# Two-layer trunk of retention, convolution and gated feed-forward phases

A Trainium2 kernel in Tile, and a series of changes to it. Each change is traced through the code, then its result is given.

The kernel runs two layers over 512 sequence positions and 32 short-step positions, with activations kept feature-major in two halves of 272 columns. Each weight row of a plain job is loaded on the SP queue into a `raw` tile, cut into an F32R high part by ScalarE and a low part by VectorE or Pool (`whi` and `wlo`, five slots each), and used in three matmuls per k tile and half. A `Pair` replaces two full products by seven half-size products over sums of weight blocks. PE and SP keep program order while Tile places semaphores and slots; `ps` and `give` hand out the PSUM banks. At a phase boundary `play` sorts a script of events by planned time and keeps DVE, Activation and Pool in that order as well.

## The inputs

The reference program's inputs, by name, type and shape:

~~~text
x_prompt: float32 [1, 512, 1024]
x_sample: float32 [8, 4, 1024]
state_ret: float32 [2, 8, 4, 128, 256]
state_conv: float32 [2, 8, 2, 1024]
norms: float32 [2, 6, 1024]
w_ffn1_up: float32 [2, 1024, 5632]
w_ffn1_down: float32 [2, 2816, 1024]
w_in: float32 [2, 1024, 8192]
conv_w: float32 [2, 3, 1024]
w_ret_out: float32 [2, 1024, 1024]
w_conv_out: float32 [2, 1024, 1024]
w_o: float32 [2, 1024, 1024]
w_ffn2_up: float32 [2, 1024, 5632]
w_ffn2_down: float32 [2, 2816, 1024]
~~~

## The kernel

This version passes the check below. Parts that the changes do not touch are left out, as marked.

~~~python
import math
from contextlib import ExitStack
import numpy as np
import concourse.bass as bass
import concourse.tile as tile
from concourse import mybir
F32 = mybir.dt.float32
F32R = mybir.dt.float32r
AF = mybir.ActivationFunctionType
ALU = mybir.AluOpType
DM = 1024
SEQ = 512
DEPTH = 2
NB = 8
TS = 4
NS = NB * TS
NT = SEQ + NS
HALF = NT // 2
PAST = 4096
NH = 4
DQK = 128
DV = 256
DFF = 2816
P = 128
KT = DM // P
FT = DFF // P
PARTS = [(0, 5), (5, 10), (10, 15), (15, 22)]
PLAIN_PARTS = 1
BUILD_AT = (6, 9, 11, 13)
EPS = 1e-6
QK_SCALE = DQK ** -0.5
C_COS, C_SIN, C_XI, C_DM = 0, 544, 1088, 1600
C_ID, C_SEL = 2112, 2240
C_ZETA, C_ZS, C_MS, C_MB, C_NEG = 2368, 2372, 2388, 2516, 2524
C_END = 2528
I_Q, I_K, I_V, I_G, I_BG, I_CG, I_XC, I_GR, I_GC = 0, 4, 8, 16, 24, 32, 40, 48, 56
RAW_BUFS = 3
HL_BUFS = 5
LOOK = 4
U_BUFS = 54
T_BUFS = 12
TAIL = 5
HEAD = 5
RSTD_AT = 5
WARM = 10
MM = 0.1157
STEP = 1.2
CHAIN_A = 3.2
LAST_B = 1.2
ONES_B = 3.3
CHAIN_B = 3.9
SUM_LAG = 3.0
URGENT = 300
def log_gammas():
    lin = np.linspace(math.log(1.0 / 32), math.log(1.0 / 512), NH, dtype=np.float32)
    gam = np.float32(1.0) - np.exp(lin.astype(np.float64)).astype(np.float32)
    return np.log(gam.astype(np.float64)).astype(np.float32)
def f32exp(x):
    return np.exp(x.astype(np.float32).astype(np.float64)).astype(np.float32)
def constant_table():
# ... lines 61 to 63 left out
    pos = np.concatenate([np.arange(SEQ), np.tile(PAST + np.arange(TS), NB)]).astype(np.float32)
    ang = (pos[:, None] * inv[None, :].astype(np.float32)).astype(np.float32).astype(np.float64)
    cos, sin = np.cos(ang).astype(np.float32).T, np.sin(ang).astype(np.float32).T
    c[:half, C_COS:C_COS + NT] = cos
# ... lines 68 to 72 left out
    for h in range(NH):
        c[:, C_XI + h * P:C_XI + (h + 1) * P] = f32exp((idx + 1) * lg[h])[None, :]
        diff = idx[None, :] - idx[:, None]
        c[:, C_DM + h * P:C_DM + (h + 1) * P] = np.where(diff >= 0, f32exp(np.maximum(diff, 0) * lg[h]), 0)
        c[:, C_ZETA + h] = f32exp((P - 1 - idx) * lg[h])
        c[:, C_ZS + h * TS:C_ZS + (h + 1) * TS] = f32exp((TS - 1 - idx[:TS]) * lg[h])[None, :]
        row, col = np.arange(P) % NS, np.arange(NS)
        d = (col[None, :] % TS - row[:, None] % TS).astype(np.float32)
        same = (col[None, :] // TS == row[:, None] // TS) & (d >= 0)
        c[:, C_MS + h * NS:C_MS + (h + 1) * NS] = np.where(same, f32exp(np.maximum(d, 0) * lg[h]), 0)
    c[:, C_ID:C_ID + P] = np.eye(P)
# ... lines 84 to 90 left out
class Job:
    def __init__(self, w, mv, evac, before=None, after=None):
        self.w, self.mv, self.evac, self.before, self.after = w, mv, evac, before, after
class Pair:
    def __init__(self, w1, w2, ops, first, rest, after=None):
        self.w1, self.w2, self.ops, self.first, self.rest, self.after = w1, w2, ops, first, rest, after
class Trunk:
    def __init__(self, ctx, tc, a):
        self.tc, self.nc, self.a = tc, tc.nc, a
        self.cp = ctx.enter_context(tc.tile_pool(name="const", bufs=1))
        self.up = ctx.enter_context(tc.tile_pool(name="act", bufs=U_BUFS))
        self.tp = ctx.enter_context(tc.tile_pool(name="tmp", bufs=T_BUFS))
        self.wp = ctx.enter_context(tc.tile_pool(name="wts", bufs=1))
        self.pp = ctx.enter_context(tc.tile_pool(name="psum", bufs=1, space=bass.MemoryType.PSUM))
        self.uid = 0
        self.jobs = []
        self.banks = self.pp.tile([P, 8 * 512], F32, tag="banks", name="banks")
        self.dp = ctx.enter_context(tc.tile_pool(name="dram", bufs=1, space=bass.MemoryType.DRAM))
        self.xd = self.dp.tile([KT, P, NT], F32, tag="xd", name="xd")
        self.turn, self.given, self.taken = 0, {}, []
        self.of_mix(False)
        self.steps, self.loads = [], []
        self.n_loaded = self.n_stepped = self.n_freed = 0
        self.last_step, self.load_of = {}, {}
        self.raw, self.hl = {}, {}
        self.side = []
        self.clock = 0.0
    def name(self, s):
        self.uid += 1
        return f"{s}_{self.uid}"
    def u(self, s, dt=F32, shape=None):
        return self.up.tile(shape or [P, NT], dt, tag="u", name=self.name(s))
    def t(self, s, dt=F32):
        return self.tp.tile([P, HALF], dt, tag="t", name=self.name(s))
    def of_mix(self, mix):
        n = 5 if mix else 6
        self.mm_banks, self.misc_banks = range(n), range(n, 8)
    def ps(self, n=1):
        at = [b for b in self.mm_banks[::n] if all(self.given.get(c, 0) is not None for c in range(b, b + n))]
        b = min(at, key=lambda b: max(self.given.get(c, 0) for c in range(b, b + n)))
        for c in range(b, b + n):
            self.given[c] = None
        ps = self.banks[:, 512 * b:512 * (b + n)]
        self.taken.append((ps, range(b, b + n)))
        return ps
    def give(self, ps):
        k = next(k for k, (p, _) in enumerate(self.taken) if p is ps)
        self.uid += 1
        for c in self.taken.pop(k)[1]:
            self.given[c] = self.uid
    def misc(self):
        self.turn += 1
        b = self.misc_banks[self.turn % len(self.misc_banks)]
        assert self.given.get(b, 0) is not None
        return self.banks[:, 512 * b:512 * (b + 1)]
    def c(self, at, n, rows=P):
        return self.const[:rows, at - C_ID:at - C_ID + n]
    def hs(self, half):
        return slice(half * HALF, (half + 1) * HALF)
    def plan(self):
        for i, j in enumerate(self.jobs):
            if isinstance(j, Pair):
                a, s, b = self.to_load(j.w1), self.to_load((j.w1, j.w2)), self.to_load(j.w2)
                self.steps += [(i, fn) for fn in self.pair_steps(i, a, s, b)]
            else:
                self.load_of[i] = a = self.to_load(j.w)
                self.steps.append((i, lambda i=i, a=a: self.prep_hi(i, a)(self.nc.vector)))
            self.last_step[i] = len(self.steps)
    def to_load(self, w):
        self.loads.append(w)
        return len(self.loads) - 1
    def load(self, upto):
        while self.n_loaded < min(upto, len(self.loads)):
            w = self.loads[self.n_loaded]
            if isinstance(w, tuple):
                self.raw[self.n_loaded] = (self.load_sums(*w), 1024)
                self.n_loaded += 1
                continue
            n = w.shape[1]
            r = self.wp.tile([P, 1024], F32, tag="raw", bufs=RAW_BUFS, name=self.name("raw"))
            self.nc.sync.dma_start(out=r[:, :n], in_=w)
            self.raw[self.n_loaded] = (r, n)
            self.n_loaded += 1
    def load_sums(self, w1, w2):
        s = self.wp.tile([P, 1024], F32, tag="s13", bufs=1, name=self.name("s13"))
        self.nc.sync.dma_start(out=s[:, :512], in_=w1[:, :512])
        self.nc.sync.dma_start(out=s[:, 512:], in_=w2[:, 512:])
        self.nc.gpsimd.dma_start(out=s.rearrange("p (b c) -> p b c", b=2),
                                 in_=w2[:, :512].unsqueeze(1).to_broadcast([P, 2, 512]), accum_op=ALU.add)
        return s
    def loaded(self, a):
        self.load(a + 1)
        return self.raw[a]
    def freed(self, a):
        del self.raw[a]
        self.n_freed += 1
        self.load(self.n_freed + RAW_BUFS + 1)
    def parts_of_weights(self, n=1024, tag="w", bufs=HL_BUFS):
        return [self.wp.tile([P, n], F32R, tag=tag + x, bufs=bufs, name=self.name(tag + x)) for x in ("hi", "lo")]
    def prep_hi(self, i, a):
        r, n = self.loaded(a)
        hi, lo = self.parts_of_weights()
        self.nc.scalar.activation(out=hi[:, :n], in_=r[:, :n], func=AF.Copy)
        self.hl[i] = (hi, lo)
        def prep_lo(eng):
            eng.tensor_tensor(out=lo[:, :n], in0=r[:, :n], in1=hi[:, :n].bitcast(F32), op=ALU.subtract)
            self.freed(a)
        return prep_lo
    def cut(self, hl, r):
        hi, lo = hl
        self.nc.scalar.activation(out=hi, in_=r, func=AF.Copy)
        self.nc.vector.tensor_tensor(out=lo, in0=r, in1=hi.bitcast(F32), op=ALU.subtract)
        return hl
    def pair_steps(self, i, a, s13, b):
        nc, d = self.nc, {}
        hl = self.hl[i] = {}
        H = slice(0, 512), slice(512, 1024)
        def s_a():
            hl["A"] = self.cut(self.parts_of_weights(), self.loaded(a)[0])
        def s_24():
            ra, s1 = self.raw[a][0], self.loaded(s13)[0][:, H[1]]
            s = d["24"] = self.wp.tile([P, 1024], F32, tag="s24", bufs=1, name=self.name("s24"))
            nc.vector.tensor_tensor(out=s[:, H[0]], in0=s1, in1=ra[:, H[0]], op=ALU.add)
            nc.vector.tensor_tensor(out=s[:, H[1]], in0=s[:, H[0]], in1=ra[:, H[1]], op=ALU.add)
            self.freed(a)
        def c_24():
            hl["24"] = self.cut(self.parts_of_weights(), d.pop("24"))
        def c_13():
            hl["13"] = self.cut(self.parts_of_weights(), self.raw[s13][0])
            self.freed(s13)
        def c_22():
            hl["22"] = self.cut(self.parts_of_weights(512, "v", 1), self.loaded(b)[0][:, H[1]])
            self.freed(b)
        return [s_a, s_24, c_24, c_13, c_22]
    def step_on(self, n, upto=10 ** 6):
        while n > 0 and self.n_stepped < len(self.steps) and self.steps[self.n_stepped][0] < upto:
            i, fn = self.steps[self.n_stepped]
            self.n_stepped += 1
            fn()
            n -= 1
    def prep(self, upto):
        if upto > 0:
            self.step_on(self.last_step[min(upto, len(self.jobs)) - 1] - self.n_stepped)
    def prep_plain(self, upto, plain):
        while self.n_stepped < len(self.steps) and self.steps[self.n_stepped][0] < upto:
            pair = isinstance(self.jobs[self.steps[self.n_stepped][0]], Pair)
            if pair and plain == 0:
                return
            plain -= pair
            self.step_on(1)
    def mm(self, ps, w, x, start, stop, again=False):
        self.nc.tensor.matmul(out=ps[:, :HALF], lhsT=w, rhs=x, start=start, stop=stop, skip_group_check=again)
    def step(self, i, k, nk, mv, banks):
        hi, lo = self.hl[i]
        ks = slice(k * P, (k + 1) * P)
        xh, xl = mv
        for half, ps in banks:
            self.mm(ps, hi[:, ks], xh[:, self.hs(half)], k == 0, False)
            self.mm(ps, hi[:, ks], xl[:, self.hs(half)], False, False)
        for half, ps in banks:
            self.mm(ps, lo[:, ks], xh[:, self.hs(half)], False, k == nk - 1)
        self.clock += 3 * len(banks) * 0.1157
    def run(self, i):
        j = self.jobs[i]
        if isinstance(j, Pair):
            self.run_pair(i, j)
            return
        self.prep(i + 1)
        self.prep_plain(i + 1 + LOOK, 2)
        if j.before:
            j.before()
        mv = j.mv()
        banks = [(0, self.ps()), (1, self.ps())]
        for k, m in enumerate(mv):
            self.step(i, k, len(mv), m, banks)
            self.tick()
        for half, ps in banks:
            self.evac(j, half, ps)
        if j.after:
            j.after()
    def run_pair(self, i, j):
        nc = self.nc
        self.prep(i + 1)
        ahead = i + (2 if isinstance(self.jobs[i + 1], Pair) else 1 + LOOK)
        hl, ops = self.hl[i], j.ops()
        X, YZ = self.ps(), self.ps(2)
        Y, Z = YZ[:, :512], YZ[:, 512:]
        yz = YZ.rearrange("p (b t) -> p b t", b=2)[:, :, :HALF]
        st = self.tp.tile([P, 3, HALF], F32, tag="st", bufs=2, name=self.name("st"))
        V = nc.vector
        def product(w, at, o, ps, start):
            hi, lo = hl[w]
            for k in range(KT // 2):
                ks = slice(at + k * P, at + (k + 1) * P)
                xh, xl = ops[o][k]
                self.mm(ps, hi[:, ks], xh, start and k == 0, False, not start)
                self.mm(ps, hi[:, ks], xl, False, False, not start)
                self.mm(ps, lo[:, ks], xh, False, k == KT // 2 - 1, not start)
        product("A", 0, "B11", X, True)
        nc.scalar.activation(out=st[:, 0], in_=X[:, :HALF], func=AF.Copy)
        self.step_on(1, ahead)
        product("24", 0, "T2", Y, True)
        product("13", 512, "T1", Z, True)
        V.tensor_tensor(out=st[:, 1:3], in0=yz, in1=st[:, 0:1].to_broadcast([P, 2, HALF]), op=ALU.add)
        self.step_on(1, ahead)
        product("A", 512, "B21", X, False)
        j.first(X[:, :HALF])
        self.step_on(1, ahead)
        product("13", 0, "T3", Y, False)
        V.tensor_tensor(out=st[:, 2], in0=Y[:, :HALF], in1=st[:, 2], op=ALU.add)
        self.step_on(1, ahead)
        product("24", 512, "B22", Z, False)
        self.step_on(1, ahead)
        product("22", 0, "T4", Y, False)
        V.tensor_tensor(out=st[:, 0:2], in0=yz, in1=st[:, 0:2], op=ALU.add)
        self.give(X)
        self.give(YZ)
        j.rest(st)
        self.step_on(1, ahead)
        self.clock += 84 * MM
        if j.after:
            j.after()
    def evac(self, j, half, ps):
        rest = j.evac(half, ps)
        self.give(ps)
        if rest:
            rest()
    def tick(self, drain=False):
        while self.side and (drain or self.clock >= self.side[0][0]):
            self.side.pop(0)[1]()
    def square_sum(self, acc, half, src, f, later=None):
        nc = self.nc
        if f == 0:
            nc.scalar.activation(out=acc[:, self.hs(half)], in_=src, func=AF.Square)
# ... lines 325 to 328 left out
        if f < KT - 1:
            nc.gpsimd.tensor_tensor(out=a, in0=a, in1=q, op=ALU.add)
            return
        def last():
            nc.vector.scalar_tensor_tensor(out=a, in0=q, scalar=EPS * DM / P, in1=a, op0=ALU.add, op1=ALU.add)
        if later is None:
            last()
        else:
            later.append(last)
    def urgent(self):
        return self.tc.high_priority(offset=URGENT)
    def parts(self, acc):
        hi, lo = self.t("ah", F32R), self.t("al", F32R)
        self.nc.scalar.activation(out=hi, in_=acc, func=AF.Copy)
        self.nc.vector.tensor_tensor(out=lo, in0=acc, in1=hi.bitcast(F32), op=ALU.subtract)
        return hi, lo
    def over_features(self, ps, terms, start=True, stop=True):
        for n, x in enumerate(terms):
            ones = self.ones_r if x.dtype == F32R else self.ones
            self.nc.tensor.matmul(out=ps[:, :HALF], lhsT=ones, rhs=x, start=start and n == 0,
                                  stop=stop and n == len(terms) - 1)
            self.clock += MM if x.dtype == F32R else 4 * MM
    def rstd(self, terms, half, out, d, ps=None):
        nc = self.nc
        if ps is None:
            ps = self.misc()
            self.over_features(ps, terms)
        y, q = self.t("y0"), self.t("yq")
        with self.urgent():
            nc.scalar.activation(out=y, in_=ps[:, :HALF], func=AF.Abs_reciprocal_sqrt, scale=1.0 / d)
            nc.vector.scalar_tensor_tensor(out=q, in0=ps[:, :HALF], scalar=-0.5 / d, in1=y, op0=ALU.mult, op1=ALU.mult)
            nc.vector.tensor_tensor(out=q, in0=q, in1=y, op=ALU.mult)
            nc.vector.scalar_tensor_tensor(out=out[:, self.hs(half)], in0=q, scalar=1.5, in1=y, op0=ALU.add, op1=ALU.mult)
    def split(self, hi, lo, x, sl):
        self.nc.scalar.activation(out=hi[:, sl], in_=x[:, sl], func=AF.Copy)
        self.nc.vector.tensor_tensor(out=lo[:, sl], in0=x[:, sl], in1=hi[:, sl].bitcast(F32), op=ALU.subtract)
    def gain(self, l, n, f):
        return self.par[:, (l * 6 + n) * KT + f:(l * 6 + n) * KT + f + 1]
    def ffn_jobs(self, ph):
# ... lines 368 to 371 left out
        ph["y"] = {}
        for pi, (p0, p1) in enumerate(PARTS):
            hh = {}
            def pair(i, hh=hh):
                st = {}
                def mv():
                    return list(zip(ph["xh"], ph["xl"]))
                def ev_gate(half, ps):
                    g = st[half] = self.t("sg")
                    nc.vector.tensor_tensor(out=g, in0=ps[:, :HALF], in1=ph["r"][:, self.hs(half)], op=ALU.mult)
                    return lambda: nc.scalar.activation(out=g, in_=g, func=AF.Silu)
                def ev_up(half, ps):
                    if half == 0:
                        hh[i] = (self.u("hh", F32R), self.u("hl", F32R))
                    s = self.hs(half)
                    t = self.t("tu")
                    nc.vector.tensor_tensor(out=t, in0=ps[:, :HALF], in1=ph["r"][:, s], op=ALU.mult)
                    hi, lo = hh[i]
                    def rest():
                        nc.vector.tensor_tensor(out=t, in0=t, in1=st[half], op=ALU.mult)
                        nc.scalar.activation(out=hi[:, s], in_=t, func=AF.Copy)
                        nc.vector.tensor_tensor(out=lo[:, s], in0=t, in1=hi[:, s].bitcast(F32), op=ALU.subtract)
                    return rest
                return [Job(up[l, n, i], mv, ev_gate), Job(up[l, n, FT + i], mv, ev_up)]
            def fast(i, hh=hh):
                st = {}
                def first(c11):
                    st["g"] = self.u("g")
                    nc.scalar.activation(out=st["g"][:, :HALF], in_=c11, func=AF.Silu)
                def rest(c):
                    g = st.pop("g")
                    hi, lo = hh[i] = (self.u("hh", F32R), self.u("hl", F32R))
                    nc.scalar.activation(out=g[:, HALF:], in_=c[:, 1], func=AF.Silu)
                    g2 = g.rearrange("p (b t) -> p b t", b=2)
                    nc.vector.scalar_tensor_tensor(out=g2, in0=c[:, 0:3:2], scalar=-1.0, in1=g2,
                                                   op0=ALU.mult, op1=ALU.mult)
                    nc.scalar.activation(out=hi, in_=g, func=AF.Copy)
                    nc.vector.tensor_tensor(out=lo, in0=g, in1=hi.bitcast(F32), op=ALU.subtract)
# ... lines 410 to 414 left out
                def mv():
                    return [hh[i] for i in range(p0, p1)]
                def ev(half, ps):
                    s = self.hs(half)
                    if pi == 0:
                        if half == 0:
                            ph["y"][m] = self.u("y")
                        nc.scalar.activation(out=ph["y"][m][:, s], in_=ps[:, :HALF], func=AF.Copy)
                    else:
                        y = ph["y"][m][:, s]
                        nc.vector.tensor_tensor(out=y, in0=ps[:, :HALF], in1=y, op=ALU.add)
                        if last:
                            self.y_stats(ph, m, half)
# ... lines 428 to 433 left out
    def build_ops(self, ph, k):
        nc, V, l = self.nc, self.nc.vector, ph["l"]
        A, B = self.hs(0), self.hs(1)
# ... lines 437 to 456 left out
    def spill(self, f):
        if self.x_changed:
            self.nc.gpsimd.dma_start(out=self.xd[f], in_=self.x[f])
    def fill(self):
        self.x = [self.u("x") for _ in range(KT)]
        for f in range(KT):
            self.nc.gpsimd.dma_start(out=self.x[f], in_=self.xd[f] if self.x_changed else self.a["x"][f])
# ... lines 464 to 475 left out
    def mix_jobs(self, ph):
# ... lines 477 to 483 left out
        def mv():
            return list(zip(ph["xh"], ph["xl"]))
# ... lines 486 to 497 left out
            def ev_q(half, ps):
                if half == 0:
                    st["q"] = self.u("q")
                rot(half, ps, st["q"], 1.0)
            def ev_k(half, ps):
                if half == 0:
                    st["k"] = self.u("k")
                rot(half, ps, st["k"], QK_SCALE)
            def ev_v(e):
                def ev(half, ps):
                    if half == 0:
                        st["v"][e] = self.u("v")
                    s = self.hs(half)
                    nc.vector.tensor_tensor(out=st["v"][e][:, s], in0=ps[:, :HALF], in1=ph["r"][:, s], op=ALU.mult)
                return ev
            def ev_g(e):
                def ev(half, ps):
                    if half == 0:
                        st["sg"][e] = self.u("sg")
                    s = self.hs(half)
                    g = st["sg"][e][:, s]
                    nc.vector.tensor_tensor(out=g, in0=ps[:, :HALF], in1=ph["r"][:, s], op=ALU.mult)
                    nc.scalar.activation(out=g, in_=g, func=AF.Silu)
                return ev
            def go():
                self.retention(ph, st)
# ... lines 524 to 526 left out
        def conv(f):
            st = {}
            def ev_cg(half, ps):
                t = st[half] = self.t("cg")
                nc.vector.tensor_tensor(out=t, in0=ps[:, :HALF], in1=ph["r2"][:, self.hs(half)], op=ALU.mult)
            def ev_xc(half, ps):
                if half == 0:
                    A = st["A"] = self.u("A")
                    S = st["S"] = self.tp.tile([P, NB, 6], F32, tag="as", bufs=2, name=self.name("as"))
                    nc.gpsimd.memset(A[:, 0:2], 0.0)
                    nc.gpsimd.tensor_copy(S[:, :, 0:2], ph["sc"][:, f])
                A, S = st["A"], st["S"]
# ... lines 539 to 567 left out
        def split_bz(f):
            bzhl[f] = (self.u("bh", F32R), self.u("bl", F32R))
            self.split(*bzhl[f], bz.pop(f), slice(0, NT))
        def split_ret(f):
            rhl[f] = (self.u("rh", F32R), self.u("rl", F32R))
            self.split(*rhl[f], ret.pop(f), slice(0, NT))
        def out_pair(m, wi, wo, hl, last):
            st = {}
            def ev_gate(half, ps):
# ... lines 577 to 597 left out
        def square_r():
            ph["r2"] = self.u("r2")
            nc.gpsimd.tensor_tensor(out=ph["r2"], in0=ph["r"], in1=ph["r"], op=ALU.mult)
        def ready_ret():
            self.tick(drain=True)
            for f in range(KT):
                split_ret(f)
        def ready_conv():
            for f in range(3):
                split_bz(f)
        def ready_merged():
            for m in range(3, KT - 1):
                mhl[m] = (self.u("mh", F32R), self.u("ml", F32R))
                self.split(*mhl[m], rm.pop(m), slice(0, NT))
        def wo(m):
            def ev(half, ps):
                if half == 0:
                    ph["y"][m] = self.u("y")
                nc.scalar.activation(out=ph["y"][m][:, self.hs(half)], in_=ps[:, :HALF], func=AF.Copy)
                self.y_stats(ph, m, half)
            return Job(a["w_o"][l, m], lambda: [mhl[f] for f in range(KT)], ev)
        def out_states():
            nc.gpsimd.dma_start(out=a["conv_out"][l], in_=ph["cs"])
# ... lines 621 to 640 left out
    def mix_start(self, ph):
# ... lines 642 to 646 left out
        ph["sc"] = self.tp.tile([P, KT, NB, 2], F32, tag="sc", bufs=1, name=self.name("sc"))
        ph["cs"] = self.tp.tile([P, KT, 18], F32, tag="cs", bufs=1, name=self.name("cs"))
        nc.gpsimd.dma_start(out=ph["sc"], in_=self.a["state_conv"][l])
    def mix_tables(self, ph, half):
        nc, s = self.nc, self.hs(half)
        r = ph["r"][:, s]
        for t in (ph["cosr"][:, s], ph["sinr"][:, s]):
            nc.vector.tensor_tensor(out=t, in0=r, in1=t, op=ALU.mult)
    def retention(self, ph, st):
# ... lines 656 to 661 left out
        S = slice(SEQ, NT)
        d = {}
        def bj(ap):
            return ap.rearrange("p (b j) -> p b j", j=TS)
        def every_b(ap):
            return ap.unsqueeze(1).to_broadcast([P, NB, TS])
        xi, dm = ph["xi"][:, h * P:(h + 1) * P], ph["dm"][:, h * P:(h + 1) * P]
        kz, qx = self.tp.tile([P, NS], F32, tag="s", bufs=4, name=self.name("kz")), None
# ... lines 670 to 682 left out
        qx = self.tp.tile([P, NS], F32, tag="s", bufs=4, name=self.name("qx"))
# ... lines 684 to 687 left out
        def load_state(g):
            s0 = d["s0", g] = self.u("s0", F32, [P, 2, DV])
            nc.gpsimd.dma_start(out=s0, in_=a["state_ret"][l, 2 * g:2 * g + 2, h].rearrange("b d e -> d b e"))
        def split_state(g):
            hi, lo = d["hl", g] = self.u("s0h", F32R, [P, 2, DV]), self.u("s0l", F32R, [P, 2, DV])
            nc.scalar.activation(out=hi, in_=d["s0", g], func=AF.Copy)
            nc.vector.tensor_tensor(out=lo, in0=d["s0", g], in1=hi.bitcast(F32), op=ALU.subtract)
# ... lines 695 to 706 left out
        def k_masks(i):
            kb4 = d["kb", i] = self.u("kb", F32R, [P, 4, P])
            nc.vector.tensor_tensor(out=kb4, in0=d["kps"][:, 0:P].unsqueeze(1).to_broadcast([P, 4, P]),
                                    in1=self.c(C_MB + 4 * i, 4).unsqueeze(2).to_broadcast([P, 4, P]), op=ALU.mult)
        def s_scores():
# ... lines 712 to 714 left out
            sm = self.tp.tile([P, NS], F32, tag="s", bufs=4, name=self.name("sm"))
            sh = self.tp.tile([P, NS], F32R, tag="s", bufs=4, name=self.name("sh"))
# ... lines 717 to 752 left out
        def p_tk():
            ps = self.misc()
            for c in range(4):
                nc.tensor.transpose(ps[:, c * P:(c + 1) * P], k[:, c * P:(c + 1) * P], ident)
            self.clock += 0.44
            d["kn"] = self.u("kn")
            nc.scalar.activation(out=d["kn"][:, :SEQ], in_=ps, func=AF.Copy, scale=self.c(C_ZETA + h, 1))
# ... lines 760 to 782 left out
        def vn(c, e0, e1):
            at = (c % 2) * DV
            return d["vn", c // 2][:, at + e0:at + e1]
        def state(c):
            return d["S", (c - 1) // 2][:, ((c - 1) % 2) * DV:((c - 1) % 2 + 1) * DV]
# ... lines 788 to 841 left out
        self.side += [(at + t, fn) for t, fn in (
# ... lines 843 to 845 left out
            (24.0, lambda: p_out(0)), (26.5, lambda: p_out(1)), (29.0, s_out), (34.0, h_norm))]
        self.side.sort(key=lambda task: task[0])
    def run_part(self, i, half, ps, k0=0, k1=KT):
        mv = self.jobs[i].mv()
        for k in range(k0, min(k1, len(mv))):
            self.step(i, k, len(mv), mv[k], [(half, ps)])
    def gpost(self, ph, f):
        at = (ph["l"] * 3 + ph["pre"] // 2) * KT + f
        return self.gp[:, at:at + 1]
    def pre_tiles(self, nxt):
        nxt["acc"], nxt["r"] = self.u("acc"), self.u("r")
        nxt["xh"] = [self.u("xh", F32R) for _ in range(KT)]
        nxt["xl"] = [self.u("xl", F32R) for _ in range(KT)]
    def pre_hi(self, nxt, f, half):
        s = self.hs(half)
        self.nc.scalar.activation(out=nxt["xh"][f][:, s], in_=self.x[f][:, s], func=AF.Copy,
                                  scale=self.gain(nxt["l"], nxt["pre"], f))
    def pre_lo(self, nxt, f, half):
        s = self.hs(half)
        self.nc.vector.scalar_tensor_tensor(
            out=nxt["xl"][f][:, s], in0=self.x[f][:, s], scalar=self.gain(nxt["l"], nxt["pre"], f),
            in1=nxt["xh"][f][:, s].bitcast(F32), op0=ALU.mult, op1=ALU.subtract)
    def pre_sum(self, nxt, f, half, later=None):
        self.square_sum(nxt["acc"], half, self.x[f][:, self.hs(half)], f, later)
    def chain(self, ev, at, ph, nxt, half):
        nc, s = self.nc, self.hs(half)
        ts = {}
        step = STEP if nxt else 0.8
        def scale(f):
            t = ts[f] = self.t("yg")
            nc.vector.scalar_tensor_tensor(out=t, in0=ph["y"][f][:, s], scalar=self.gpost(ph, f), in1=ph["ry"][:, s],
                                           op0=ALU.mult, op1=ALU.mult)
        def add(f):
            x = self.x[f][:, s]
            nc.vector.tensor_tensor(out=x, in0=x, in1=ts.pop(f), op=ALU.add)
            if nxt is None:
                nc.sync.dma_start(out=self.a["y"][f, :, s], in_=x)
        for f in range(KT):
            t = at + step * f
            ev(t, lambda f=f: scale(f))
            ev(t + step + 0.4, lambda f=f: add(f))
            if nxt is not None:
                ev(t + step + 0.8, lambda f=f: self.pre_hi(nxt, f, half))
                ev(t + 2 * step + 0.8, lambda f=f: self.pre_lo(nxt, f, half))
                ev(t + step + (1.2 if half else SUM_LAG), lambda f=f: self.pre_sum(nxt, f, half))
    def finish(self, ev, ph, d):
        nc, s = self.nc, self.hs(1)
        ts = {}
        ps = self.misc()
        def gain(f):
            t = ts[f] = self.t("yg")
            nc.scalar.activation(out=t, in_=ph["y"][f][:, s], func=AF.Copy, scale=self.gpost(ph, f))
        def norm():
            self.over_features(ps, [ph["sq"]], start=False)
            self.rstd(None, 1, ph["ry"], DM, ps)
        def mult(f, eng):
            eng.tensor_tensor(out=ts[f], in0=ts[f], in1=ph["ry"][:, s], op=ALU.mult)
        def add(f, eng):
            x = self.x[f][:, s]
            eng.tensor_tensor(out=x, in0=x, in1=ts[f], op=ALU.add)
        def store(f0, f1):
            for f in range(f0, f1):
                nc.sync.dma_start(out=self.a["y"][f, :, s], in_=self.x[f][:, s])
        V, G = nc.vector, nc.gpsimd
        ev(0.05, lambda: self.over_features(ps, [ph["yacc"][:, s]], stop=False))
        for f in range(KT):
            ev(0.2 if f == KT - 1 else 0.06 - d * max(0, 2 - f), lambda f=f: gain(f))
        ev(0.3, norm)
        for eng, tiles, cost in ((V, (0, 1, 2, 6, 7), 0.7), (G, (3, 4, 5), 1.45)):
            for n, f in enumerate(tiles):
                ev(1.0 + cost * n, lambda f=f, eng=eng: mult(f, eng))
                ev(1.0 + cost * (n + 1) + 0.01, lambda f=f, eng=eng: add(f, V if f == 5 else eng))
        for f0, f1, at in ((0, 2, 2.5), (2, 3, 3.2), (3, 5, 4.2), (5, 8, 6.0)):
            ev(at, lambda f0=f0, f1=f1: store(f0, f1))
    def head_part(self, ev, at, nxt, i0, half):
        banks = []
        d = KT * 3 * MM
        def step(k):
            if not banks:
                banks.extend(self.ps() for _ in range(3))
            for n in range(3):
                self.step(i0 + n, k, KT, (nxt["xh"][k], nxt["xl"][k]), [(half, banks[n])])
        def part(n):
            banks.append(self.ps())
            self.run_part(i0 + n, half, banks[n])
        for k in range(KT):
            ev(at + k * d / KT * 3, lambda k=k: step(k))
        for n in range(3, HEAD):
            ev(at + n * d, lambda n=n: part(n))
        return banks
    def boundary(self, ph, nxt, i):
        nc, script = self.nc, []
        def ev(t, fn):
            script.append((t, len(script), fn))
        self.fill()
        self.x_changed = True
        mvs = [self.jobs[i + n].mv() for n in range(TAIL)]
        d = len(mvs[0]) * 3 * MM
        tb = -d * TAIL
        banks = {}
        self.prep(i + TAIL)
        self.tc.keep_in_program_order(nc.scalar.preload_act_table(AF.Abs_reciprocal_sqrt))
        ph["ry"] = self.u("ry")
        def part(n, half):
            banks[n, half] = self.ps()
            self.run_part(i + n, half, banks[n, half], 0, RSTD_AT if (n, half) == (0, 1) else KT)
        def between():
            self.rstd([ph["yacc"][:, self.hs(0)]], 0, ph["ry"], DM)
            self.run_part(i, 1, banks[0, 1], RSTD_AT)
        for half in range(2):
            at = -d * TAIL * (2 - half)
            for n in range(TAIL):
                ev(at + d * n, lambda n=n, half=half: part(n, half))
                ev(at + d * (n + 1) + 0.1, lambda n=n, half=half: self.evac(self.jobs[i + n], half, banks[n, half]))
        ev(tb + RSTD_AT * 3 * MM, between)
        if nxt is not None:
            self.pre_tiles(nxt)
            ev(-0.001, lambda: self.of_mix(nxt["kind"] == "mix"))
        self.chain(ev, tb + CHAIN_A, ph, nxt, 0)
        if nxt is None:
            self.finish(ev, ph, d)
        else:
            ev(LAST_B, lambda: ph["last"].pop()())
            ev(ONES_B, lambda: self.rstd([ph["yacc"][:, self.hs(1)]], 1, ph["ry"], DM))
            self.chain(ev, CHAIN_B, ph, nxt, 1)
            V, G = nc.vector, nc.gpsimd
            self.head_script(ev, nxt, i + TAIL)
            for hi, lo, eng in ((tb + d + 0.9, tb + d + 1.9, G), (tb + 2 * d + 0.9, tb + 2 * d + 1.9, G),
                                (tb + 3 * d + 2, -0.5, V), (tb + 4 * d + 2, 7.0, V), (6.0, 7.0, G), (20.0, 21.0, G)):
                self.later_prep(ev, hi, lo, eng)
        self.play(script)
        if nxt is not None:
            self.head_rest(nxt, i + TAIL)
    def play(self, script):
        E = mybir.EngineType
        with self.tc.manual_schedule(engines={E.DVE, E.Activation, E.Pool}):
            for _, _, fn in sorted(script, key=lambda e: e[:2]):
                fn()
    def n_stepped_job(self):
        i = self.steps[self.n_stepped][0]
        self.n_stepped += 1
        return i, self.load_of[i]
    def later_prep(self, ev, hi, lo, eng):
        d = []
        def first():
            i, a = self.n_stepped_job()
            d.append(self.prep_hi(i, a))
        ev(hi, first)
        ev(lo, lambda: d[0](eng))
    def head_script(self, ev, nxt, i0, ones_a=3):
        nc = self.nc
        d = KT * 3 * MM
        if nxt["kind"] == "mix":
            self.mix_start(nxt)
        banks, out = [], [{}, {}]
        banks.append(self.head_part(ev, 0.0, nxt, i0, 0))
        def copy(n, half):
            t = out[half][n] = self.t("out")
            nc.scalar.activation(out=t, in_=banks[half][n][:, :HALF], func=AF.Copy)
            self.give(banks[half][n])
        todo = []
        def rest(half):
            first = (3, 4) if nxt["kind"] == "mix" else ()
            for n in (*first, *(n for n in range(HEAD) if n not in first)):
                if n == 0 and first:
                    self.mix_tables(nxt, half)
                todo.append(self.jobs[i0 + n].evac(half, out[half].get(n, banks[half][n])))
                if n not in out[half]:
                    self.give(banks[half][n])
            if half == 1:
                for fn in todo:
                    if fn:
                        fn()
        ev(ones_a * d + 0.5, lambda: self.rstd([nxt["acc"][:, self.hs(0)]], 0, nxt["r"], DM))
        banks.append(self.head_part(ev, HEAD * d, nxt, i0, 1))
        ev((HEAD + 3) * d + 0.5, lambda: self.rstd([nxt["acc"][:, self.hs(1)]], 1, nxt["r"], DM))
        for half in range(2):
            for n in range(3):
                ev((HEAD * half + 3) * d + 0.1 + 0.3 * n, lambda n=n, half=half: copy(n, half))
        ev((ones_a + 2) * d + 2.5, lambda: rest(0))
        nxt["rest"] = lambda: rest(1)
    def head_rest(self, nxt, i0):
        nxt["rest"]()
        if nxt["kind"] == "mix":
            for f in range(KT):
                self.spill(f)
    def begin(self, ph):
        nc, a = self.nc, self.a
        script = []
        def ev(t, fn):
            script.append((t, len(script), fn))
        nc.scalar.preload_act_table(AF.Abs_reciprocal_sqrt)
        nc.sync.dma_start(out=self.par, in_=a["norms"])
        self.x = [self.u("x") for _ in range(KT)]
        raw = [self.wp.tile([P, 1024], F32, tag="raw", bufs=RAW_BUFS, name=self.name("raw")) for _ in range(3)]
        hl = self.hl
        for n in range(3):
            hl[n] = self.parts_of_weights()
        self.pre_tiles(ph)
        A, B = self.hs(0), self.hs(1)
        def load_x(f0, f1, s):
            for f in range(f0, f1):
                nc.sync.dma_start(out=self.x[f][:, s], in_=a["x"][f, :, s])
        def load_w(n, g):
            nc.sync.dma_start(out=raw[n][:, 512 * g:512 * g + 512], in_=self.jobs[n].w[:, 512 * g:512 * g + 512])
        load_x(0, 2, A)
        for n in range(3):
# ... lines 1053 to 1057 left out
        load_x(0, 4, B)
        self.n_loaded = self.n_stepped = self.n_freed = 3
        def w_hi(n, g):
            ks = slice(512 * g, 512 * g + 512)
            nc.scalar.activation(out=hl[n][0][:, ks], in_=raw[n][:, ks], func=AF.Copy)
        def w_lo(n, g):
            ks = slice(512 * g, 512 * g + 512)
            nc.vector.tensor_tensor(out=hl[n][1][:, ks], in0=raw[n][:, ks], in1=hl[n][0][:, ks].bitcast(F32),
                                    op=ALU.subtract)
        def x(f, half):
            self.pre_hi(ph, f, half)
            self.pre_lo(ph, f, half)
        def w(n, g):
            w_hi(n, g)
            w_lo(n, g)
        t = -9.0
        for fn in (lambda: x(0, 0), lambda: w(0, 0), lambda: w(1, 0), lambda: w(2, 0), lambda: x(1, 0), lambda: x(2, 0),
                   lambda: x(3, 0), lambda: x(4, 0), lambda: w(0, 1), lambda: w(1, 1), lambda: w(2, 1),
                   lambda: x(5, 0), lambda: x(6, 0), lambda: x(7, 0)):
            ev(t, fn)
            t += 0.1
        def more():
            self.load(5)
            load_x(4, 8, B)
            self.load(6)
            for n in range(4):
                self.pre_sum(ph, n, 0)
# ... lines 1085 to 1091 left out
            self.pre_sum(ph, 7, 0)
        def sums():
            for n in range(KT):
                self.pre_sum(ph, n, 1, later)
        later = []
        ev(-1.0, more)
        ev(KT * 9 * MM + 1.0, sums)
        ev(KT * 3 * MM * HEAD + 3.0, lambda: later[0]())
        self.head_script(ev, ph, 0, HEAD)
# ... lines 1101 to 1111 left out
    def trunk(self):
# ... lines 1113 to 1116 left out
        self.const = self.cp.tile([P, C_END - C_ID], F32, tag="ct", name="ct")
        self.par = self.cp.tile([P, DEPTH * 6 * KT], F32, tag="par", name="par")
        self.cw = self.cp.tile([P, DEPTH * 3 * KT], F32, tag="cw", name="cw")
        self.gp = self.cp.tile([P, DEPTH * 3 * KT], F32, tag="gp", name="gp")
        self.qm = self.cp.tile([P, NB * (P + TS)], F32R, tag="qm", name="qm")
        self.l1 = self.cp.tile([P, P], F32R, tag="l1", name="l1")
        self.ones = self.cp.tile([P, P], F32, tag="ones", name="ones")
        self.ones_r = self.cp.tile([P, P], F32R, tag="ones_r", name="ones_r")
# ... lines 1125 to 1147 left out
def build(nc, dram):
    with tile.TileContext(nc) as tc, ExitStack() as ctx:
        t = Trunk(ctx, tc, dram)
        with tc.manual_schedule(engines={mybir.EngineType.PE, mybir.EngineType.SP}):
            t.trunk()
def tiles_of(w):
    *b, k, m = w.shape
    w = w.reshape(*b, k // P, P, m // P, P)
    n = len(b)
    return np.ascontiguousarray(w.transpose(*range(n), n + 2, n + 1, n, n + 3)).reshape(*b, m // P, P, k)
def kernel(**inputs):
# ... lines 1159 to 1184 left out
    dram = {n: nc.dram_tensor("in_" + n, v.shape, F32, kind="ExternalInput").ap() for n, v in arrays.items()}
    for n, s in outs.items():
        dram[n] = nc.dram_tensor("out_" + n, s, F32, kind="ExternalOutput").ap()
# ... lines 1188 to 1201 left out
~~~

## The check

Each version is built for the chip and then run in the instruction-level simulator with its race detector on. The run must end, and the outputs must be finite and agree with the reference within bounds. A version can fail by a data race (a PSUM bank conflict among them), a semaphore race, a deadlock, NaN or inf, wrong values, a read of memory that it has not written, or a refusal by the build. The simulator fills memory that was never written with NaN and refuses most reads of bytes that still belong to an earlier tile. Tile gives a tile its slot at its first write; tiles of one tag take their slots in the order in which the code first writes them, while other ready work may be reordered; a deadlock over slots is found when the kernel is built.

## Change 1, to the kernel above

~~~diff
--- before.py
+++ after.py
@@ -150,8 +150,8 @@
     def plan(self):
         for i, j in enumerate(self.jobs):
             if isinstance(j, Pair):
-                a, s, b = self.to_load(j.w1), self.to_load((j.w1, j.w2)), self.to_load(j.w2)
-                self.steps += [(i, fn) for fn in self.pair_steps(i, a, s, b)]
+                a, b = self.to_load(j.w1), self.to_load(j.w2)
+                self.steps += [(i, fn) for fn in self.pair_steps(i, a, b)]
             else:
                 self.load_of[i] = a = self.to_load(j.w)
                 self.steps.append((i, lambda i=i, a=a: self.prep_hi(i, a)(self.nc.vector)))
@@ -162,29 +162,18 @@
     def load(self, upto):
         while self.n_loaded < min(upto, len(self.loads)):
             w = self.loads[self.n_loaded]
-            if isinstance(w, tuple):
-                self.raw[self.n_loaded] = (self.load_sums(*w), 1024)
-                self.n_loaded += 1
-                continue
             n = w.shape[1]
             r = self.wp.tile([P, 1024], F32, tag="raw", bufs=RAW_BUFS, name=self.name("raw"))
             self.nc.sync.dma_start(out=r[:, :n], in_=w)
             self.raw[self.n_loaded] = (r, n)
             self.n_loaded += 1
-    def load_sums(self, w1, w2):
-        s = self.wp.tile([P, 1024], F32, tag="s13", bufs=1, name=self.name("s13"))
-        self.nc.sync.dma_start(out=s[:, :512], in_=w1[:, :512])
-        self.nc.sync.dma_start(out=s[:, 512:], in_=w2[:, 512:])
-        self.nc.gpsimd.dma_start(out=s.rearrange("p (b c) -> p b c", b=2),
-                                 in_=w2[:, :512].unsqueeze(1).to_broadcast([P, 2, 512]), accum_op=ALU.add)
-        return s
     def loaded(self, a):
         self.load(a + 1)
         return self.raw[a]
     def freed(self, a):
         del self.raw[a]
         self.n_freed += 1
-        self.load(self.n_freed + RAW_BUFS + 1)
+        self.load(self.n_freed + RAW_BUFS)
     def parts_of_weights(self, n=1024, tag="w", bufs=HL_BUFS):
         return [self.wp.tile([P, n], F32R, tag=tag + x, bufs=bufs, name=self.name(tag + x)) for x in ("hi", "lo")]
     def prep_hi(self, i, a):
@@ -201,29 +190,33 @@
         self.nc.scalar.activation(out=hi, in_=r, func=AF.Copy)
         self.nc.vector.tensor_tensor(out=lo, in0=r, in1=hi.bitcast(F32), op=ALU.subtract)
         return hl
-    def pair_steps(self, i, a, s13, b):
+    def pair_steps(self, i, a, b):
         nc, d = self.nc, {}
         hl = self.hl[i] = {}
         H = slice(0, 512), slice(512, 1024)
         def s_a():
             hl["A"] = self.cut(self.parts_of_weights(), self.loaded(a)[0])
+        def s_13():
+            ra, rb = self.loaded(a)[0], self.loaded(b)[0]
+            s = d["13"] = self.wp.tile([P, 1024], F32, tag="sums", bufs=2, name=self.name("s13"))
+            nc.vector.tensor_tensor(out=s[:, H[0]], in0=ra[:, H[0]], in1=rb[:, H[0]], op=ALU.add)
+            nc.vector.tensor_tensor(out=s[:, H[1]], in0=rb[:, H[0]], in1=rb[:, H[1]], op=ALU.add)
         def s_24():
-            ra, s1 = self.raw[a][0], self.loaded(s13)[0][:, H[1]]
-            s = d["24"] = self.wp.tile([P, 1024], F32, tag="s24", bufs=1, name=self.name("s24"))
+            ra, s1 = self.raw[a][0], d["13"][:, H[1]]
+            s = d["24"] = self.wp.tile([P, 1024], F32, tag="sums", bufs=2, name=self.name("s24"))
             nc.vector.tensor_tensor(out=s[:, H[0]], in0=s1, in1=ra[:, H[0]], op=ALU.add)
             nc.vector.tensor_tensor(out=s[:, H[1]], in0=s[:, H[0]], in1=ra[:, H[1]], op=ALU.add)
             self.freed(a)
         def c_24():
             hl["24"] = self.cut(self.parts_of_weights(), d.pop("24"))
         def c_13():
-            hl["13"] = self.cut(self.parts_of_weights(), self.raw[s13][0])
-            self.freed(s13)
+            hl["13"] = self.cut(self.parts_of_weights(), d.pop("13"))
         def c_22():
-            hl["22"] = self.cut(self.parts_of_weights(512, "v", 1), self.loaded(b)[0][:, H[1]])
+            hl["22"] = self.cut(self.parts_of_weights(512, "v", 1), self.raw[b][0][:, H[1]])
             self.freed(b)
-        return [s_a, s_24, c_24, c_13, c_22]
-    def step_on(self, n, upto=10 ** 6):
-        while n > 0 and self.n_stepped < len(self.steps) and self.steps[self.n_stepped][0] < upto:
+        return [s_a, s_13, s_24, c_24, c_13, c_22]
+    def step_on(self, n):
+        while n > 0 and self.n_stepped < len(self.steps):
             i, fn = self.steps[self.n_stepped]
             self.n_stepped += 1
             fn()
@@ -271,7 +264,6 @@
     def run_pair(self, i, j):
         nc = self.nc
         self.prep(i + 1)
-        ahead = i + (2 if isinstance(self.jobs[i + 1], Pair) else 1 + LOOK)
         hl, ops = self.hl[i], j.ops()
         X, YZ = self.ps(), self.ps(2)
         Y, Z = YZ[:, :512], YZ[:, 512:]
@@ -288,25 +280,25 @@
                 self.mm(ps, lo[:, ks], xh, False, k == KT // 2 - 1, not start)
         product("A", 0, "B11", X, True)
         nc.scalar.activation(out=st[:, 0], in_=X[:, :HALF], func=AF.Copy)
-        self.step_on(1, ahead)
+        self.step_on(1)
         product("24", 0, "T2", Y, True)
         product("13", 512, "T1", Z, True)
         V.tensor_tensor(out=st[:, 1:3], in0=yz, in1=st[:, 0:1].to_broadcast([P, 2, HALF]), op=ALU.add)
-        self.step_on(1, ahead)
+        self.step_on(1)
         product("A", 512, "B21", X, False)
         j.first(X[:, :HALF])
-        self.step_on(1, ahead)
+        self.step_on(1)
         product("13", 0, "T3", Y, False)
         V.tensor_tensor(out=st[:, 2], in0=Y[:, :HALF], in1=st[:, 2], op=ALU.add)
-        self.step_on(1, ahead)
+        self.step_on(1)
         product("24", 512, "B22", Z, False)
-        self.step_on(1, ahead)
+        self.step_on(1)
         product("22", 0, "T4", Y, False)
         V.tensor_tensor(out=st[:, 0:2], in0=yz, in1=st[:, 0:2], op=ALU.add)
         self.give(X)
         self.give(YZ)
         j.rest(st)
-        self.step_on(1, ahead)
+        self.step_on(1)
         self.clock += 84 * MM
         if j.after:
             j.after()
@@ -971,7 +963,7 @@
             V, G = nc.vector, nc.gpsimd
             self.head_script(ev, nxt, i + TAIL)
             for hi, lo, eng in ((tb + d + 0.9, tb + d + 1.9, G), (tb + 2 * d + 0.9, tb + 2 * d + 1.9, G),
-                                (tb + 3 * d + 2, -0.5, V), (tb + 4 * d + 2, 7.0, V), (6.0, 7.0, G), (20.0, 21.0, G)):
+                                (tb + 3 * d + 2, 3.0, V), (tb + 4 * d + 2, 7.0, V), (6.0, 7.0, G), (20.0, 21.0, G)):
                 self.later_prep(ev, hi, lo, eng)
         self.play(script)
         if nxt is not None:
~~~

The change builds the pair sums with vector adds into `sums` tiles instead of accumulating DMAs, limits loads to `RAW_BUFS`, drops the bound on `step_on`, and moves one `later_prep` low part from -0.5 to 3.0. Two things are to be checked: whether each `wlo` tile is written before `head_part` multiplies by it, and whether unbounded `step_on` calls claim only slots whose release can still come.

After `self.prep(i + TAIL)`, the six `later_prep` entries take jobs `i0` to `i0 + 5` in order, where `i0` is `i + TAIL`. The third serves `i0 + 2`: its copy runs at `tb + 3 * d + 2`, which is 2 - 2d and negative, and the subtraction that writes `lo` runs at 3.0. `head_part` for half 0 starts at 0.0 and calls `step(k)` every 2.777 / 8 * 3 = 1.04. `play` emits by time, so k = 0, 1 and 2 come before the subtraction. Each multiplies by `lo[:, ks]` of `i0` to `i0 + 2`. PE keeps program order, and its three matmuls on the third `wlo` tile have no earlier write to wait for.

In `run_pair` six calls meet six steps per pair, so the lead of two steps does not grow and the last pair stops at the eight plain jobs before `i0`. The running pair holds three of five `w` slots; further claims wait on its matmuls, which read no new tile, so the slots come back.

The k = 0 matmul therefore reads `wlo` bytes that still belong to an earlier weight's tile. A chip would multiply by wrong low parts.

Verdict: it reads memory that it has not written, or goes out of bounds.

Result: the version read memory that it had not written, or went out of bounds.

~~~text
RuntimeError: Attempt to read data for sbuf tensor wlo_712_4523 (id: 609) accessed memory that's potentially conflicting with
  - wlo_624_4011 (line 178, 
~~~

## Change 2, to the kernel above

~~~diff
--- before.py
+++ after.py
@@ -150,8 +150,8 @@
     def plan(self):
         for i, j in enumerate(self.jobs):
             if isinstance(j, Pair):
-                a, s, b = self.to_load(j.w1), self.to_load((j.w1, j.w2)), self.to_load(j.w2)
-                self.steps += [(i, fn) for fn in self.pair_steps(i, a, s, b)]
+                a, b = self.to_load(j.w1), self.to_load(j.w2)
+                self.steps += [(i, fn) for fn in self.pair_steps(i, a, b)]
             else:
                 self.load_of[i] = a = self.to_load(j.w)
                 self.steps.append((i, lambda i=i, a=a: self.prep_hi(i, a)(self.nc.vector)))
@@ -162,29 +162,18 @@
     def load(self, upto):
         while self.n_loaded < min(upto, len(self.loads)):
             w = self.loads[self.n_loaded]
-            if isinstance(w, tuple):
-                self.raw[self.n_loaded] = (self.load_sums(*w), 1024)
-                self.n_loaded += 1
-                continue
             n = w.shape[1]
             r = self.wp.tile([P, 1024], F32, tag="raw", bufs=RAW_BUFS, name=self.name("raw"))
             self.nc.sync.dma_start(out=r[:, :n], in_=w)
             self.raw[self.n_loaded] = (r, n)
             self.n_loaded += 1
-    def load_sums(self, w1, w2):
-        s = self.wp.tile([P, 1024], F32, tag="s13", bufs=1, name=self.name("s13"))
-        self.nc.sync.dma_start(out=s[:, :512], in_=w1[:, :512])
-        self.nc.sync.dma_start(out=s[:, 512:], in_=w2[:, 512:])
-        self.nc.gpsimd.dma_start(out=s.rearrange("p (b c) -> p b c", b=2),
-                                 in_=w2[:, :512].unsqueeze(1).to_broadcast([P, 2, 512]), accum_op=ALU.add)
-        return s
     def loaded(self, a):
         self.load(a + 1)
         return self.raw[a]
     def freed(self, a):
         del self.raw[a]
         self.n_freed += 1
-        self.load(self.n_freed + RAW_BUFS + 1)
+        self.load(self.n_freed + RAW_BUFS)
     def parts_of_weights(self, n=1024, tag="w", bufs=HL_BUFS):
         return [self.wp.tile([P, n], F32R, tag=tag + x, bufs=bufs, name=self.name(tag + x)) for x in ("hi", "lo")]
     def prep_hi(self, i, a):
@@ -201,29 +190,33 @@
         self.nc.scalar.activation(out=hi, in_=r, func=AF.Copy)
         self.nc.vector.tensor_tensor(out=lo, in0=r, in1=hi.bitcast(F32), op=ALU.subtract)
         return hl
-    def pair_steps(self, i, a, s13, b):
+    def pair_steps(self, i, a, b):
         nc, d = self.nc, {}
         hl = self.hl[i] = {}
         H = slice(0, 512), slice(512, 1024)
         def s_a():
             hl["A"] = self.cut(self.parts_of_weights(), self.loaded(a)[0])
+        def s_13():
+            ra, rb = self.loaded(a)[0], self.loaded(b)[0]
+            s = d["13"] = self.wp.tile([P, 1024], F32, tag="sums", bufs=2, name=self.name("s13"))
+            nc.vector.tensor_tensor(out=s[:, H[0]], in0=ra[:, H[0]], in1=rb[:, H[0]], op=ALU.add)
+            nc.vector.tensor_tensor(out=s[:, H[1]], in0=rb[:, H[0]], in1=rb[:, H[1]], op=ALU.add)
         def s_24():
-            ra, s1 = self.raw[a][0], self.loaded(s13)[0][:, H[1]]
-            s = d["24"] = self.wp.tile([P, 1024], F32, tag="s24", bufs=1, name=self.name("s24"))
+            ra, s1 = self.raw[a][0], d["13"][:, H[1]]
+            s = d["24"] = self.wp.tile([P, 1024], F32, tag="sums", bufs=2, name=self.name("s24"))
             nc.vector.tensor_tensor(out=s[:, H[0]], in0=s1, in1=ra[:, H[0]], op=ALU.add)
             nc.vector.tensor_tensor(out=s[:, H[1]], in0=s[:, H[0]], in1=ra[:, H[1]], op=ALU.add)
             self.freed(a)
         def c_24():
             hl["24"] = self.cut(self.parts_of_weights(), d.pop("24"))
         def c_13():
-            hl["13"] = self.cut(self.parts_of_weights(), self.raw[s13][0])
-            self.freed(s13)
+            hl["13"] = self.cut(self.parts_of_weights(), d.pop("13"))
         def c_22():
-            hl["22"] = self.cut(self.parts_of_weights(512, "v", 1), self.loaded(b)[0][:, H[1]])
+            hl["22"] = self.cut(self.parts_of_weights(512, "v", 1), self.raw[b][0][:, H[1]])
             self.freed(b)
-        return [s_a, s_24, c_24, c_13, c_22]
-    def step_on(self, n, upto=10 ** 6):
-        while n > 0 and self.n_stepped < len(self.steps) and self.steps[self.n_stepped][0] < upto:
+        return [s_a, s_13, s_24, c_24, c_13, c_22]
+    def step_on(self, n):
+        while n > 0 and self.n_stepped < len(self.steps):
             i, fn = self.steps[self.n_stepped]
             self.n_stepped += 1
             fn()
@@ -271,7 +264,6 @@
     def run_pair(self, i, j):
         nc = self.nc
         self.prep(i + 1)
-        ahead = i + (2 if isinstance(self.jobs[i + 1], Pair) else 1 + LOOK)
         hl, ops = self.hl[i], j.ops()
         X, YZ = self.ps(), self.ps(2)
         Y, Z = YZ[:, :512], YZ[:, 512:]
@@ -288,25 +280,25 @@
                 self.mm(ps, lo[:, ks], xh, False, k == KT // 2 - 1, not start)
         product("A", 0, "B11", X, True)
         nc.scalar.activation(out=st[:, 0], in_=X[:, :HALF], func=AF.Copy)
-        self.step_on(1, ahead)
+        self.step_on(1)
         product("24", 0, "T2", Y, True)
         product("13", 512, "T1", Z, True)
         V.tensor_tensor(out=st[:, 1:3], in0=yz, in1=st[:, 0:1].to_broadcast([P, 2, HALF]), op=ALU.add)
-        self.step_on(1, ahead)
+        self.step_on(1)
         product("A", 512, "B21", X, False)
         j.first(X[:, :HALF])
-        self.step_on(1, ahead)
+        self.step_on(1)
         product("13", 0, "T3", Y, False)
         V.tensor_tensor(out=st[:, 2], in0=Y[:, :HALF], in1=st[:, 2], op=ALU.add)
-        self.step_on(1, ahead)
+        self.step_on(1)
         product("24", 512, "B22", Z, False)
-        self.step_on(1, ahead)
+        self.step_on(1)
         product("22", 0, "T4", Y, False)
         V.tensor_tensor(out=st[:, 0:2], in0=yz, in1=st[:, 0:2], op=ALU.add)
         self.give(X)
         self.give(YZ)
         j.rest(st)
-        self.step_on(1, ahead)
+        self.step_on(1)
         self.clock += 84 * MM
         if j.after:
             j.after()
~~~

The change computes the pair sums with vector adds into `sums` tiles instead of accumulating DMAs, limits loads ahead to `RAW_BUFS`, and removes the job bound from `step_on`. Two things are to be checked: whether both raw tiles of a pair stay held until the last step that reads them, and whether steps run ahead in `run_pair` claim `w`, `v` and `sums` slots without a circular wait.

`raw[a]` is read by `s_a`, `s_13` and `s_24`, and `self.freed(a)` ends `s_24`. `raw[b]` is read by `s_13` and `c_22`, and `self.freed(b)` ends `c_22`. Frees follow load order, so `self.load(self.n_freed + RAW_BUFS)` keeps at most three loads unfreed, and `s_13` needs two. Each slot is reloaded only behind readers already emitted.

A job has at most three `w` tiles, so the tile five places back belongs to an earlier job, whose matmuls come first on PE. The one `v` slot waits for the running pair's `product("22", 0, "T4", Y, False)`, which reads no newer tile. `c_24` and `c_13` release both `sums` slots ahead of the next `s_13`. Outside `play`, ScalarE and VectorE are in no `manual_schedule`, so a waiting copy holds up only what depends on it and later tiles of its tag.

Each of the last four plain jobs before a pair takes two pair steps through `prep_plain`, which makes one pair and two steps more. Six calls match six steps, so the lead stays at two. The last pair thus reaches 2 + 6 = 8 plain jobs, exactly those that fill `ph["y"]`, and `later_prep` starts with the next phase's first job, as before the change. Inside `play` its first five copies then take the slots of the five tail jobs, whose matmuls are emitted earlier. The sixth, at 20.0, waits for half 1 matmuls whose `xh` and `xl` are written by events up to 15.5.

Verdict: it passes the check.

Result: the version passed the check.

## Change 3, to the kernel above

~~~diff
--- before.py
+++ after.py
@@ -292,21 +292,21 @@
         product("24", 0, "T2", Y, True)
         product("13", 512, "T1", Z, True)
         V.tensor_tensor(out=st[:, 1:3], in0=yz, in1=st[:, 0:1].to_broadcast([P, 2, HALF]), op=ALU.add)
-        self.step_on(1, ahead)
+        self.step_on(1)
         product("A", 512, "B21", X, False)
         j.first(X[:, :HALF])
-        self.step_on(1, ahead)
+        self.step_on(1)
         product("13", 0, "T3", Y, False)
         V.tensor_tensor(out=st[:, 2], in0=Y[:, :HALF], in1=st[:, 2], op=ALU.add)
-        self.step_on(1, ahead)
+        self.step_on(1)
         product("24", 512, "B22", Z, False)
-        self.step_on(1, ahead)
+        self.step_on(1)
         product("22", 0, "T4", Y, False)
         V.tensor_tensor(out=st[:, 0:2], in0=yz, in1=st[:, 0:2], op=ALU.add)
         self.give(X)
         self.give(YZ)
         j.rest(st)
-        self.step_on(1, ahead)
+        self.step_on(1)
         self.clock += 84 * MM
         if j.after:
             j.after()
~~~

The change removes the `ahead` bound from five of the six `step_on` calls in `run_pair`, so weight steps may run into later jobs. Two things are to be checked: whether the `w` and `v` slots claimed by early steps are released by matmuls that do not wait on those steps, and whether the `raw` and `s13` loads, in their queue order, can always get a slot.

A pair has five steps and `run_pair` six calls, of which only the first stays bounded. The lead grows by one per pair until the next pair is complete, which the seven pairs of `(15, 22)` reach. The pair before the last then prepares five of the eight jobs that fill `ph["y"]`; the last prepares the other three and N0 and N1 of the next phase. So `later_prep` takes N2 onward.

The tail's five `whi` slots pass to N0 to N4. The fourth entry, N5, copies at `tb + 4 * d + 2` = 2 - 2.43 = -0.43 and needs a sixth. N0 to N4 stay held until `head_part` for half 1, from 13.9, has read them. Those matmuls need `xh` of half 1, written by `pre_hi` on Activation from 5.9. `play` keeps Activation in script order, so `pre_hi` stands behind N5's copy, and the circle closes.

N5, N6 and N7 fill the three `raw` slots; the fourth load ahead waits for N5's copy. `v` and `s13` belong to pairs already finished and take no part.

Verdict: it deadlocks.

Result: the version deadlocked.

~~~text
DeadlockException: Deadlock detected!
Tile sc_2926_19499 (needed by I-19501, InstDMACopy from kernel.py::649) is waiting for a slot of tag 'sc' of pool 'tmp' (bufs=1); all of that tag's slots are held by sc_685_4281.
Tile as_1145_7412 (needed by I-7414, InstTensorCopy from kernel.py::537) is waiting for a slot of tag 'as' of pool 'tmp' (bufs=2); all of that tag's slots are held by as_1084_6947, as_1123_7224.
Tile whi_727_4600 (needed by I-4602, InstActivation from kernel.py::193) is waiting for a slot of tag 'whi' of pool 'wts' (bufs=5); all of that tag's slots are held by whi_633_4059, whi_640_4084, whi_702_4466, whi_709_4503, whi_718_4553.
[cut]
~~~
